# Two-layer trunk: differential attention, gated delta net and convolutional feed-forwards

A Trainium2 kernel in Tile, and a series of changes to it. Each change is traced through the code, then its result is given.

The kernel keeps 256 tokens of width 2048 in `x` and runs attention, a feed-forward, a gated delta net and a second feed-forward over it. `dense` and `dense_tok` stream weight chunks into the `raw` ring, split them into `whi` and `wlo` on the scalar and vector engines, and accumulate products in the two `dps` slots of PSUM. After every chunk `self.tick()` resumes each generator in `bg` once, so normalisation, attention weights and the delta-net work are written into the code between chunks. The order between engines follows from the bytes each instruction reads and writes, and each tag has a fixed number of slots that are granted in the order of first writes. In `gdn`, four blocks of four key heads share the `s4`, `lt`, `qkt` and `tmp` slots.

## The inputs

The reference program's inputs, by name, type and shape:

~~~text
x: float32 [1, 256, 2048]
mixer_norm: float32 [2, 2048]
ffn_norm: float32 [2, 2048]
diff_w_qkv: float32 [1, 2048, 6144]
diff_q_norm: float32 [1, 128]
diff_k_norm: float32 [1, 128]
diff_lambda_q1: float32 [1, 128]
diff_lambda_k1: float32 [1, 128]
diff_lambda_q2: float32 [1, 128]
diff_lambda_k2: float32 [1, 128]
diff_subln: float32 [1, 256]
diff_w_o: float32 [1, 2048, 2048]
gdn_w_in: float32 [1, 2048, 12352]
gdn_conv_w: float32 [1, 4, 8192]
gdn_A_log: float32 [1, 32]
gdn_dt_bias: float32 [1, 32]
gdn_norm: float32 [1, 128]
gdn_w_out: float32 [1, 4096, 2048]
ffn_w_up: float32 [2, 2048, 11008]
ffn_conv_w: float32 [2, 3, 11008]
ffn_conv_b: float32 [2, 11008]
ffn_w_down: float32 [2, 5504, 2048]
~~~

## The kernel

This version passes the check below.

~~~python
import math
from collections import deque
from contextlib import ExitStack
import concourse.bass as bass
import concourse.tile as tile
from concourse import mybir
F32 = mybir.dt.float32
F32R = mybir.dt.float32r
AF = mybir.ActivationFunctionType
ALU = mybir.AluOpType
AX = mybir.AxisListType
PSUM = bass.MemoryType.PSUM
DATA = mybir.DependencyInfo(mybir.DependencyClass.Sync, mybir.DependencyReason.DATA)
P = 128
T = 256
D = 2048
KD = D // P
EPS = 1e-6
CK = 4
WARM = 18
LNEXP = "natural_log_exp_and_others"
class Trunk:
    def __init__(self, ctx, tc):
        self.tc, self.nc = tc, tc.nc
        nc = self.nc
        self.bg = deque()
        self.cp = ctx.enter_context(tc.tile_pool(name="cp", bufs=1))
        self.wp = ctx.enter_context(tc.tile_pool(name="wp", bufs=2))
        self.sp = ctx.enter_context(tc.tile_pool(name="sp", bufs=2))
        self.dps = ctx.enter_context(tc.tile_pool(name="dps", bufs=2, space=PSUM))
        self.dr = ctx.enter_context(tc.tile_pool(name="dr", bufs=1, space=bass.MemoryType.DRAM))
        self.mps = ctx.enter_context(tc.tile_pool(name="mps", bufs=4, space=PSUM))
        self.ones = self.cp.tile([P, P], F32, tag="ones", name="ones")
        nc.vector.memset(self.ones, 1.0)
        self.eps = self.cp.tile([P, 1], F32, tag="eps", name="eps")
        nc.vector.memset(self.eps, EPS)
        self.x = self.cp.tile([P, KD, T], F32, tag="x", name="x")
        self.hs = self.cp.tile([P, KD * 2 * T], F32R, tag="h", name="h")
        self.h = self.rows(self.hs, KD)
        self.onesr = self.cp.tile([P, P], F32R, tag="onesr", name="onesr")
        nc.vector.tensor_copy(self.onesr, self.ones)
        self.squares = []
        self.ss = None
        self.stat = False
        nc.scalar.preload_act_table_set(LNEXP)
    def rows(self, t, n):
        return [t[:, k * 2 * T:(k + 1) * 2 * T].rearrange("p (i t) -> p i t", i=2) for k in range(n)]
    def mp(self):
        return self.mps.tile([P, 512], F32, tag="mp", name="mp")
    def spawn(self, gen):
        self.bg.append(gen)
    def tick(self):
        for g in list(self.bg):
            if next(g, self) is self:
                self.bg.remove(g)
    def weights(self, ap):
        nc = self.nc
        nk, n = ap.shape[1:]
        def tile_(tag, dt, bufs):
            t = self.wp.tile([P, CK * T], dt, tag=tag, name=tag, bufs=bufs)
            return t[:, :nk * n].rearrange("p (k n) -> p k n", n=n)
        raw, hi, lo = tile_("raw", F32, 4), tile_("whi", F32R, 4), tile_("wlo", F32R, 4)
        self.loaded = nc.sync.dma_start(raw, ap)
        self.cast = nc.scalar.copy(hi, raw)
        nc.vector.tensor_tensor(lo, raw, hi.bitcast(F32), ALU.subtract)
        return hi, lo
    def chunks(self, kt, ck, first=0):
        c = [(k, min(ck, kt - k)) for k in range(0, kt, ck)]
        return [(0, first), (first, c[0][1] - first)] + c[1:] if first else c
    def banks(self):
        return self.dps.tile([P, 2, 2 * T], F32, tag="ps", name="ps")
    def dense(self, w, kt, acts, tiles=2, lead=0, wide=True):
        nc = self.nc
        ps = self.banks()
        n = 2 * T if wide else T
        for k0, nk in self.chunks(kt, CK, lead):
            hi, lo = self.weights(w[:, k0:k0 + nk, :])
            steps = [(k, c) for k in range(nk) for c in range(tiles)]
            if k0 + nk == kt:
                steps = [(k, c) for c in range(tiles) for k in range(nk)]
            for k, c in steps:
                a = acts(k0 + k)
                first, last = k0 + k == 0, k0 + k == kt - 1
                s = slice(c * P, (c + 1) * P)
                nc.tensor.matmul(ps[:, c, :n], hi[:, k, s], self.turns(a[:, :n // T, :]), start=first, stop=False)
                nc.tensor.matmul(ps[:, c, :T], lo[:, k, s], self.turns(a[:, :1, :]), start=False, stop=last and wide)
                if not wide:
                    nc.tensor.matmul(ps[:, c, :T], hi[:, k, s], self.turns(a[:, 1:, :]), start=False, stop=last)
            self.tick()
        return ps
    def turns(self, a):
        return a.rearrange("p i (q j) -> p i j q", q=2)
    def halves(self, ps):
        return [ps[:, :, i * T:(i + 1) * T].rearrange("p c (j q) -> p c q j", q=2) for i in range(2)]
    def merge(self, ps, u, pool=None, scaled=True):
        nc = self.nc
        n = u.shape[1]
        main, small = self.halves(ps[:, :n])
        v = "p c (q j) -> p c q j"
        if pool is None:
            r = self.rstd.rearrange("p (q j) -> p q j", q=2).unsqueeze(1).to_broadcast([P, n, 2, P])
            nc.vector.tensor_tensor(u.rearrange(v, q=2), main, r, ALU.mult)
            return
        t = pool.tile([P, 2, T], F32, tag="mt", name="mt", bufs=2)[:, :n]
        nc.scalar.copy(t.rearrange(v, q=2), small)
        nc.vector.tensor_tensor(u.rearrange(v, q=2), main, t.rearrange(v, q=2), ALU.add)
        if scaled:
            self.scale(u)
    def scale(self, u):
        self.nc.vector.tensor_tensor(u, u, self.rstd.unsqueeze(1).to_broadcast([P, u.shape[1], T]), ALU.mult)
    def dense_tok(self, w, kt, acts):
        nc = self.nc
        ps = self.banks()
        for k0, nk in self.chunks(kt, CK // 2):
            hi, lo = self.weights(w[:, k0:k0 + nk, :])
            for k in range(nk):
                a = acts(k0 + k)
                first, last = k0 + k == 0, k0 + k == kt - 1
                for c in range(2):
                    ah, al = (a[:, i, c * P:(c + 1) * P] for i in range(2))
                    wh, wl = self.turns(hi[:, k:k + 1, :]), self.turns(lo[:, k:k + 1, :])
                    nc.tensor.matmul(ps[:, c, :], ah, wh, start=first, stop=False)
                    nc.tensor.matmul(ps[:, c, :], ah, wl, start=False, stop=False)
                    nc.tensor.matmul(ps[:, c, :], al, wh, start=False, stop=last)
            self.tick()
        return ps
    def h_acts(self, k):
        return self.h[k]
    def norm_tile(self, k, gcol):
        nc = self.nc
        xt = self.x[:, k, :]
        hi, lo = self.h[k][:, 0, :], self.h[k][:, 1, :]
        nc.scalar.mul(hi, xt, gcol)
        nc.vector.scalar_tensor_tensor(lo, xt, gcol, hi.bitcast(F32), ALU.mult, ALU.subtract)
        self.squares.append(k)
    def add_squares(self):
        nc = self.nc
        for k in self.squares:
            if self.ss is None:
                self.ss = self.sp.tile([P, T], F32, tag="ss", name="ss", bufs=1)
                nc.scalar.square(self.ss, self.x[:, k, :])
                continue
            sq = self.sp.tile([P, T], F32, tag="sq", name="sq", bufs=2)
            nc.scalar.square(sq, self.x[:, k, :])
            nc.vector.tensor_tensor(self.ss, self.ss, sq, ALU.add)
        self.squares = []
    def first_squares(self, pool):
        nc = self.nc
        s2 = pool.tile([P, 2, T], F32, tag="s2", name="s2")
        for k in range(0, KD, 2):
            q2 = s2 if k == 0 else pool.tile([P, 2, T], F32, tag="sq", name="q2", bufs=2)
            with self.tc.issue_after(self.cast.ins):
                nc.scalar.square(q2, self.x[:, k:k + 2, :])
            if k:
                nc.vector.tensor_tensor(s2, s2, q2, ALU.add)
            if k % 4:
                yield
        self.ss = self.sp.tile([P, T], F32, tag="ss", name="ss", bufs=1)
        nc.vector.tensor_tensor(self.ss, s2[:, 0, :], s2[:, 1, :], ALU.add)
        self.squares = []
    def norm_stat(self, wait=1, pool=None):
        nc = self.nc
        r = self.sp.tile([P, T + 2], F32, tag="rstd", name="rstd", bufs=1)
        self.rstd, self.rstdc = r[:, :T], r[:, T:]
        for _ in range(wait):
            yield
        if pool is not None:
            yield from self.first_squares(pool)
        self.add_squares()
        yield
        self.add_squares()
        ss, self.ss = self.ss, None
        ps = self.mp()
        nc.tensor.matmul(ps[:, :T], self.ones, ss, start=True, stop=True)
        for c in range(2):
            last = nc.tensor.matmul(
                ps[:, T + c:T + c + 1], ss[:, c * P:(c + 1) * P], self.ones[:, :1], start=True, stop=True)
        m = self.sp.tile([P, T + 2], F32, tag="sq", name="ms", bufs=2)
        nc.vector.tensor_scalar(m, ps[:, :T + 2], 1.0 / D, EPS, ALU.mult, ALU.add)
        with self.lnexp(last):
            self.root = nc.scalar.activation(r, m, AF.Ln)
            nc.scalar.activation(r, r, AF.Exp, scale=-0.5)
        nc.vector.tensor_tensor(m, m, r, ALU.mult)
        nc.vector.tensor_tensor(m, m, r, ALU.mult)
        nc.vector.tensor_scalar(m, m, -0.5, 1.5, ALU.mult, ALU.add)
        nc.vector.tensor_tensor(r, r, m, ALU.mult)
        self.stat = True
    def lnexp(self, inst):
        p = self.nc.scalar.preload_act_table_set(LNEXP)
        self.tc.add_manual_dep(p.ins, inst.ins.name, DATA)
        return self.tc.issue_after(p.ins)
    def conv(self, out, u, taps, bias):
        nc = self.nc
        n = len(taps)
        if bias is None:
            nc.scalar.mul(out, u, taps[n - 1])
        else:
            nc.scalar.activation(out, u, AF.Identity, bias=bias, scale=taps[n - 1])
        for j in range(1, n):
            nc.vector.scalar_tensor_tensor(
                out[:, j:], u[:, :T - j], taps[n - 1 - j], out[:, j:], ALU.mult, ALU.add)
    def rsqrt(self, out, ps, n):
        nc = self.nc
        nc.scalar.activation(out, ps, AF.Ln, bias=self.eps, scale=1.0 / n)
        nc.scalar.activation(out, out, AF.Exp, scale=-0.5)
    def split(self, out, a):
        self.nc.scalar.copy(out[:, 0], a)
        self.nc.vector.tensor_tensor(out[:, 1], a, out[:, 0].bitcast(F32), ALU.subtract)
    def total(self, out, parts):
        n = len(parts)
        for i, p in enumerate(parts):
            for j in range(2):
                last = self.nc.tensor.matmul(out, self.onesr, self.pairs(p[:, j]), start=i + j == 0, stop=i + j == n)
        return last
    def pairs(self, a):
        return a.rearrange("p c t -> p t c") if len(a.shape) == 3 else a.rearrange("p (c t) -> p t c", c=2)
    def apart(self, ps):
        return ps.rearrange("p (t c) -> p c t", c=2)
    def add_x(self, k, n, ps, wide=True):
        x = self.x[:, k:k + n, :].rearrange("p c (q j) -> p c q j", q=2)
        for part in self.halves(ps)[:1 + wide]:
            self.nc.vector.tensor_tensor(x, part, x, ALU.add)
    def add_out(self, blk, ps, done, wide=True):
        self.add_x(2 * blk, 2, ps, wide)
        if done:
            for c in range(2):
                done(2 * blk + c)
            self.add_squares()
    def project(self, w, kt, acts, done, final=False):
        n = KD // 2
        for b in range(n):
            ps = self.dense(w[b], kt, acts)
            if b < n - final:
                self.add_out(b, ps, done)
                continue
            for c in range(2):
                k = 2 * b + c
                self.add_x(k, 1, ps[:, c:c + 1])
                done(k)
    def ffn(self, w_up, w_down, nj, cols_ap, done, final=False):
        nc = self.nc
        self.spawn(self.norm_stat())
        with self.tc.tile_pool(name="fp", bufs=1) as fp:
            cols = fp.tile([P, 8 * nj + 64], F32, tag="fcols", name="fcols")[:, :8 * nj]
            cols = cols.rearrange("p (t h j) -> p t h j", t=4, h=2)
            nc.scalar.dma_start(cols, cols_ap)
            acts = []
            rows = self.rows(fp.tile([P, nj * 2 * T], F32R, tag="ac", name="ac"), nj)
            for j in range(nj):
                ps = self.dense(w_up[j], KD, self.h_acts)
                c = []
                u = fp.tile([P, 2, T], F32, tag="u", name="u", bufs=2)
                self.merge(ps, u, fp)
                for half in range(2):
                    o = fp.tile([P, T], F32, tag=f"cv{half}", name="cv", bufs=2)
                    c4 = [cols[:, t, half, j:j + 1] for t in range(4)]
                    self.conv(o, u[:, half, :], c4[:3], c4[3])
                    c.append(o)
                nc.scalar.activation(c[1], c[1], AF.Silu)
                a = c[0]
                nc.vector.tensor_tensor(a, c[0], c[1], ALU.mult)
                ac = rows[j]
                self.split(ac, a)
                acts.append(ac)
            self.project(w_down, nj, lambda k: acts[k], done, final)
    def attention(self, w_qk, w_v, w_o, nh, dist_ap, ident_ap, qg, kg, lvec, sub, start, done, lambda_init):
        nc, mp = self.nc, self.mp
        with self.tc.tile_pool(name="at", bufs=1) as at:
            self.spawn(self.norm_stat(4, at))
            qgs = at.tile([P, 1], F32, tag="qgs", name="qgs")
            subs = at.tile([P, 2], F32, tag="subs", name="subs")
            lp = at.tile([P, 2], F32, tag="lp", name="lp")
            nlam = at.tile([P, 1], F32, tag="nlam", name="nlam")
            dist = at.tile([P, 384], F32, tag="dist", name="dist")
            ident = at.tile([P, P], F32, tag="ident", name="ident")
            rng = [slice(0, P), slice(P, 384)]
            def prepare():
                for _ in range(5):
                    yield
                with self.tc.issue_after(self.loaded.ins):
                    nc.sync.dma_start(dist, dist_ap)
                    nc.sync.dma_start(ident, ident_ap)
                nc.vector.tensor_scalar(qgs, qg, P ** -0.5, None, ALU.mult)
                nc.vector.tensor_scalar(subs, sub, 1.0 - lambda_init, None, ALU.mult)
                for i in range(2):
                    nc.vector.tensor_tensor(
                        lp[:, i:i + 1], lvec[:, 2 * i:2 * i + 1], lvec[:, 2 * i + 1:2 * i + 2], ALU.mult)
                yield
                pl = mp()
                nc.tensor.matmul(pl[:, :2], self.ones, lp, start=True, stop=True)
                nc.scalar.activation(lp, pl[:, :2], AF.Exp)
                nc.vector.tensor_scalar(nlam, lp[:, 1:2], lp[:, 0:1], -lambda_init, ALU.subtract, ALU.add)
            self.spawn(prepare())
            def squares(r):
                sq = at.tile([P, 2, T], F32, tag="sq", name="sq", bufs=2)
                nc.scalar.square(sq, r)
                sp = at.tile([P, 2, 2, T], F32R, tag="sqp", name="sqp", bufs=3)
                self.split(sp, sq)
                return sp
            def normed(ps, gain):
                r = at.tile([P, 2, T], F32, tag="qkr", name="qkr", bufs=3)
                self.merge(ps, r, at, False)
                qn = at.tile([P, 2, T], F32, tag="qkn", name="qkn", bufs=4)
                def finish():
                    self.scale(r)
                    return squares(r)
                sq = finish() if self.stat else None
                def go(sq):
                    while not self.stat:
                        yield
                    sq = sq or finish()
                    yield
                    pn = mp()
                    self.total(pn, [sq])
                    ri = at.tile([P, 2, T], F32, tag="ri", name="ri", bufs=2)
                    self.rsqrt(ri, self.apart(pn), P)
                    nc.vector.scalar_tensor_tensor(qn, r, gain, ri, ALU.mult, ALU.mult)
                return qn, go(sq)
            def weigh(h, qn, kn, go, aT):
                yield from go
                yield
                slope = 2.0 ** (-8.0 * (h + 1) / nh)
                l = at.tile([P, 2, 2], F32, tag="l", name="l", bufs=2)
                pr = []
                for s in range(2):
                    sc = mp()
                    nc.tensor.matmul(sc[:, rng[0]], qn[:, s, :P], kn[:, s, :P], start=True, stop=True)
                    nc.tensor.matmul(sc[:, rng[1]], qn[:, s, P:], kn[:, s, :], start=True, stop=True)
                    t = at.tile([P, 384], F32, tag="sc", name="sc", bufs=4)
                    nc.vector.scalar_tensor_tensor(t, dist, -slope, sc[:, :384], ALU.mult, ALU.add)
                    nm = at.tile([P, 2], F32, tag="nm", name="nm", bufs=4)
                    for c in range(2):
                        nc.vector.tensor_reduce(nm[:, c:c + 1], t[:, rng[c]], AX.X, ALU.max, negate=True)
                        nc.scalar.activation(t[:, rng[c]], t[:, rng[c]], AF.Exp, bias=nm[:, c:c + 1],
                                             accum_out=l[:, s, c:c + 1])
                    pr.append(t)
                nc.vector.reciprocal(l, l)
                nc.vector.tensor_scalar(l[:, 1, :], l[:, 1, :], nlam, None, ALU.mult)
                for c in range(2):
                    a, b = pr[0][:, rng[c]], pr[1][:, rng[c]]
                    nc.vector.tensor_scalar(a, a, l[:, 0, c:c + 1], None, ALU.mult)
                    nc.vector.scalar_tensor_tensor(a, b, l[:, 1, c:c + 1], a, ALU.mult, ALU.add)
                yield
                yield
                pt = mp()
                for i in range(3):
                    nc.tensor.transpose(pt[:, i * P:(i + 1) * P], pr[0][:, i * P:(i + 1) * P], ident)
                nc.vector.tensor_copy(aT, pt[:, :384])
            outs = []
            def values(h, v, aT):
                yield
                po = mp()
                for e in range(2):
                    o = po[:, e * T:(e + 1) * T]
                    es = slice(e * P, (e + 1) * P)
                    nc.tensor.matmul(o, v[:, 0, es], aT[:, :T], start=True, stop=False)
                    nc.tensor.matmul(o[:, P:], v[:, 1, es], aT[:, T:], start=False, stop=True)
                sq = squares(po.rearrange("p (e t) -> p e t", e=2))
                yield
                pn = mp()
                self.total(pn[:, :T], [sq[:, :, e, :] for e in range(2)])
                ri = at.tile([P, 2, T], F32, tag="ri", name="ori", bufs=2)
                self.rsqrt(ri[:, 0, :].rearrange("p (c t) -> p c t", c=2), self.apart(pn[:, :T]), 2 * P)
                for e in range(2):
                    on = at.tile([P, T], F32, tag="on", name="on", bufs=2)
                    nc.vector.scalar_tensor_tensor(
                        on, po[:, e * T:(e + 1) * T], subs[:, e:e + 1], ri[:, 0, :], ALU.mult, ALU.mult)
                    ac = at.tile([P, 2, T], F32R, tag=f"ac{h}_{e}", name="ac")
                    self.split(ac, on)
                    outs.append(ac)
            aTs = []
            for h in range(nh):
                acts, lead = (self.h_acts, 0) if h else (start, 1)
                qn, go = normed(self.dense(w_qk[h], KD, acts, lead=lead), qgs)
                self.spawn(go)
                kn, go = normed(self.dense(w_qk[nh + h], KD, self.h_acts), kg)
                aT = at.tile([P, 384], F32, tag=f"aT{h}", name="aT")
                self.spawn(weigh(h, qn, kn, go, aT))
                aTs.append(aT)
            for h in range(0, nh, 2):
                pv = self.dense_tok(w_v[h // 2], KD, self.h_acts)
                v = at.tile([P, 2, 2 * T], F32, tag="v", name="v", bufs=2)
                for c in range(2):
                    nc.scalar.mul(v[:, c, :], pv[:, c, :], self.rstdc[:, c:c + 1])
                for i in range(2):
                    self.spawn(values(h + i, v[:, :, i * T:(i + 1) * T], aTs[h + i]))
            self.project(w_o, 2 * nh, lambda k: self.await_(outs, k), done)
    def await_(self, items, k):
        while len(items) <= k:
            self.tick()
        return items[k]
    def gdn(self, w_gate, w_in, w_z, w_out, nb, hb, gate_ap, const_ap, conv_col, ng, done):
        nc, tc, mp = self.nc, self.tc, self.mp
        nq = nb * hb
        nv = 2 * nq
        gh = min(2, hb)
        gv = 2 * gh
        with tc.tile_pool(name="gd", bufs=1) as gd:
            self.spawn(self.norm_stat())
            con = gd.tile([P, T], F32, tag="con", name="con")
            nc.sync.dma_start(con, const_ap[:, :T])
            ident, mask = con[:, :P], con[:, P:]
            early = gd.tile([P, 2 * T], F32, tag="qs", name="early", bufs=2)
            nc.sync.dma_start(early[:, :P], const_ap[:, T:])
            gp = gd.tile([P, 2, nv], F32, tag="gp", name="gp")
            nc.sync.dma_start(gp, gate_ap)
            TTs, Tas = [], []
            for i in range(2):
                TTs.append(gd.tile([P, 2 * gv, P], F32, tag=f"TT{i}", name="TT"))
                Tas.append(gd.tile([P, 2 * gv, 64], F32, tag=f"Ta{i}", name="Ta"))
                nc.gpsimd.memset(TTs[i], 0.0)
                nc.gpsimd.memset(Tas[i][:64], 0.0)
            quad = [slice(32 * s, 32 * s + 32) for s in range(4)]
            flat = "p i c -> p (i c)"
            gates = {}
            def lin(ps):
                u = gd.tile([P, 2, T], F32, tag="u", name="u", bufs=1)
                self.merge(ps, u)
                return u
            def convs(u, tiles):
                c = gd.tile([P, 2, T], F32, tag="cv", name="cv", bufs=4)
                for i in range(2):
                    self.conv(c[:, i, :], u[:, i, :], [conv_col(t, tiles[i]) for t in range(4)], None)
                nc.scalar.activation(c, c, AF.Silu)
                return c
            def keys(hq, c, cc, b0, res):
                sq = gd.tile([P, 2, T], F32, tag="qs", name="qs", bufs=2)
                nc.scalar.square(sq, c)
                sp = gd.tile([P, 2, 2, T], F32R, tag="qp", name="qp", bufs=1)
                self.split(sp, sq)
                def fetch():
                    d = gd.tile([P, 2, 384], F32, tag="lt", name="lt", bufs=hb)
                    nc.sync.dma_start(d, gates["rows"][2 * hq:2 * hq + 2, :].unsqueeze(0).to_broadcast([P, 2, 384]))
                    return d
                d = fetch() if "rows" in gates else None
                yield
                yield
                while "rows" not in gates:
                    yield
                if d is None:
                    d = fetch()
                    yield
                    yield
                gc = gates["col"]
                dv = d[:, :, :T].rearrange("p v (t c) -> p v t c", t=2)
                m4 = mask.unsqueeze(1).unsqueeze(1).to_broadcast([P, 2, 2, P])
                nc.vector.tensor_tensor(dv, dv, m4, ALU.add)
                pn = mp()
                with self.lnexp(self.total(pn, [sp])):
                    self.rsqrt(sq, self.apart(pn), 1)
                    for v in range(2):
                        for t, s in ((1, d[:, v, :P]), (0, d[:, v, P:])):
                            nc.scalar.activation(s, s, AF.Exp, bias=gc[:, t, 2 * hq + v:2 * hq + v + 1])
                nc.vector.tensor_tensor(c, c, sq, ALU.mult)
                q, k = c[:, 0, :], c[:, 1, :]
                yield
                yield
                prods = []
                for r in (k, q):
                    p = mp()
                    nc.tensor.matmul(p[:, :P], k[:, P:], r[:, P:], start=True, stop=True)
                    nc.tensor.matmul(p[:, P:384], k[:, :P], r, start=True, stop=True)
                    prods.append(p)
                lt = d
                qkt = gd.tile([P, 2, 384], F32, tag="qkt", name="qkt", bufs=hb)
                for v in range(2):
                    nc.vector.scalar_tensor_tensor(
                        qkt[:, v], prods[1][:, :384], P ** -0.5, d[:, v], ALU.mult, ALU.mult)
                    nc.vector.tensor_tensor(lt[:, v], prods[0][:, :384], d[:, v], ALU.mult)
                for v in range(2):
                    b = b0 + v
                    lv = lt[:, v, :T].rearrange("p (t c) -> p t c", t=2)
                    for r in quad:
                        nc.gpsimd.tensor_copy(
                            cc[r, :, 2 * b:2 * b + 2].rearrange("p c t -> p t c"), lv[r, :, r])
                    res.append((lt[:, v], qkt[:, v]))
            def invert(cc, lqs, inv):
                while len(lqs) < 2 * hb:
                    yield
                x = gd.tile([P, 32, 32], F32, tag="s4", name="X", bufs=3)
                nc.vector.transpose(x.rearrange(flat), cc.rearrange(flat))
                t = gd.tile([P, 32, 32], F32, tag="s4", name="Ti", bufs=3)
                nc.vector.tensor_scalar(t, x, -1.0, None, ALU.mult)
                nc.vector.memset(t.rearrange(flat)[:, ::33], 1.0)
                for j in range(1, 31):
                    m = 31 - j
                    tmp = gd.tile([P, T], F32, tag="tmp", name="tmp", bufs=1)
                    w = tmp[:, :m * j].rearrange("p (i c) -> p i c", c=j)
                    nc.vector.tensor_tensor(
                        w, x[:, j + 1:, j:j + 1].to_broadcast([P, m, j]),
                        t[:, j:j + 1, :j].to_broadcast([P, m, j]), ALU.mult)
                    nc.vector.tensor_tensor(t[:, j + 1:, :j], t[:, j + 1:, :j], w, ALU.subtract)
                    if j % 3:
                        yield
                ttc = gd.tile([P, 32, 32], F32, tag="s4", name="ttc", bufs=3)
                nc.vector.transpose(ttc.rearrange("p m i -> p i m"), t)
                tcc = gd.tile([P, 32, 32], F32, tag="s4", name="tcc", bufs=3)
                nc.vector.transpose(tcc.rearrange("p m c -> p c m"), t.rearrange("p i c -> p c i"))
                inv += [ttc, tcc]
            def levels(TT, Ta, lts, ttc, tcc, m0):
                nm = 2 * len(lts)
                ms = slice(m0, m0 + nm)
                lview = [lt[:, :T].rearrange("p (t c) -> p t c", t=2) for lt in lts]
                def small(n):
                    return mp()[:, :nm * n].rearrange("p (m c) -> p m c", m=nm)
                for s in (1, 3, 0, 2):
                    nc.gpsimd.tensor_copy(TT[quad[s], :, quad[s]], ttc[quad[s], ms, :])
                for s in range(2):
                    nc.gpsimd.tensor_copy(Ta[quad[s], :, quad[s]], tcc[quad[s], ms, :])
                pp = small(32)
                for m in range(nm):
                    for s in (0, 2):
                        nc.tensor.matmul(pp[quad[s + 1], m, :], lview[m // 2][quad[s], m % 2, quad[s + 1]],
                                         tcc[quad[s], m0 + m, :], start=True, stop=True)
                pc = gd.tile([P, 2 * gv, 32], F32, tag="pc", name="pc", bufs=2)
                nc.vector.tensor_copy(pc[quad[1]], pp[quad[1]])
                nc.scalar.copy(pc[quad[3]], pp[quad[3]])
                yield
                px, py = small(32), small(32)
                for m in range(nm):
                    for s in (2, 0):
                        nc.tensor.matmul(px[quad[s], m, :], pc[quad[s + 1], m, :], ttc[quad[s + 1], m0 + m, :],
                                         start=True, stop=True)
                    nc.tensor.matmul(py[quad[1], m, :], TT[quad[1], m, quad[1]], pc[quad[1], m, :],
                                     start=True, stop=True)
                nc.vector.tensor_scalar(Ta[quad[1], :, quad[0]], py[quad[1]], -1.0, None, ALU.mult)
                for s in (0, 2):
                    nc.scalar.mul(TT[quad[s], :, quad[s + 1]], px[quad[s]], -1.0)
                yield
                pq = small(64)
                for m in range(nm):
                    nc.tensor.matmul(pq[64:, m, :], lview[m // 2][:64, m % 2, 64:], Ta[:64, m, :], start=True, stop=True)
                nc.vector.tensor_copy(Ta[64:], pq[64:])
                yield
                pz = small(64)
                for m in range(nm):
                    nc.tensor.matmul(pz[:64, m, :], Ta[64:, m, :], TT[64:, m, 64:], start=True, stop=True)
                nc.vector.tensor_scalar(TT[:64, :, 64:], pz[:64], -1.0, None, ALU.mult)
            def to_tokens(c, vt, g, ready):
                yield
                yield
                p = mp()
                for t in range(2):
                    for i in range(2):
                        nc.tensor.transpose(p[:, (2 * t + i) * P:(2 * t + i + 1) * P], c[:, i, t * P:(t + 1) * P], ident)
                nc.scalar.copy(vt[:, :, g:g + 2, :], p.rearrange("p (t v c) -> p t v c", t=2, v=2))
                ready.append(g)
            def group(gi, gr, lqs, inv, vt, ready, zts, acts):
                TT, Ta = TTs[gi % 2], Tas[gi % 2]
                n = 2 * len(gr)
                while len(inv) < 2:
                    yield
                yield
                yield
                sub = lqs[2 * gr[0]:2 * gr[-1] + 2]
                yield from levels(TT, Ta, [lt for lt, _ in sub], *inv, 4 * gr[0])
                while len(ready) < len(gr):
                    yield
                yield
                def prod(terms):
                    p = mp().rearrange("p (v c) -> p v c", c=P)
                    for v in range(n):
                        for i, (l, r) in enumerate(terms):
                            nc.tensor.matmul(p[:, v, :], l(v), r[:, v, :], start=i == 0, stop=i == len(terms) - 1)
                    return p[:, :n, :]
                w0 = gd.tile([P, gv, P], F32, tag="w0", name="w0", bufs=1)
                w1, r1 = vt[:, 0], vt[:, 1]
                nc.scalar.copy(w0[:, :n, :], prod([(lambda v: TT[:, 2 * v + 1, :], vt[:, 0])]))
                yield
                yield
                p = prod([(lambda v: sub[v][0][:, T:], w0)])
                nc.vector.tensor_tensor(r1[:, :n, :], r1[:, :n, :], p, ALU.subtract)
                yield
                yield
                nc.scalar.copy(w1[:, :n, :], prod([(lambda v: TT[:, 2 * v, :], r1)]))
                s = gd.tile([P, 2, gv], F32, tag="os", name="os", bufs=2)
                os = []
                for t in range(2):
                    if t == 0:
                        o = prod([(lambda v: sub[v][1][:, P:T], w0)])
                    else:
                        yield
                        yield
                        o = prod([(lambda v: sub[v][1][:, T:], w0), (lambda v: sub[v][1][:, :P], w1)])
                    sq = gd.tile([P, gv, P], F32, tag="qs", name="osq", bufs=2)
                    nc.scalar.square(sq[:, :n, :], o)
                    last = nc.vector.tensor_reduce(s[:, t, :n], sq[:, :n, :], AX.X, ALU.add)
                    os.append(o)
                with self.lnexp(last):
                    self.rsqrt(s[:, :, :n], s[:, :, :n], P)
                while gi not in zts:
                    yield
                ys = []
                for t in range(2):
                    y = zts[gi][:, t]
                    for v in range(n):
                        nc.vector.scalar_tensor_tensor(
                            y[:, v, :], os[t][:, v, :], s[:, t, v:v + 1], y[:, v, :], ALU.mult, ALU.mult)
                    ys.append(y)
                yield
                yield
                yield
                for v0 in range(0, n, 2):
                    p = mp()
                    for i in range(2):
                        for t in range(2):
                            a = i * T + t * P
                            nc.tensor.transpose(p[:, a:a + P], ys[t][:, v0 + i, :], ident)
                    oc = gd.tile([P, 2, 2, T], F32R, tag="oc", name="oc", bufs=hb)
                    pv = p.rearrange("p (v t) -> p v t", v=2)
                    nc.scalar.mul(oc[:, :, 0, :], pv, ng)
                    nc.vector.scalar_tensor_tensor(
                        oc[:, :, 1, :], pv, ng, oc[:, :, 0, :].bitcast(F32), ALU.mult, ALU.subtract)
                    acts += [oc[:, i] for i in range(2)]
            def out(b, acts):
                for blk in range(KD // 2):
                    ps = self.dense(w_out[b * (KD // 2) + blk], 2 * hb, lambda k: self.await_(acts, k), wide=False)
                    self.add_out(blk, ps, done if b == nb - 1 else None, False)
            pg = self.dense(w_gate, KD, self.h_acts, tiles=1, wide=False)
            self.spawn(self.gates(gd, pg, nv, gp, ident, early, gates))
            pend = None
            for b in range(nb):
                heads = range(b * hb, (b + 1) * hb)
                cc = gd.tile([P, 32, 32], F32, tag="s4", name="Cc", bufs=3)
                nc.gpsimd.memset(cc, 0.0)
                lqs, inv, acts, zts, vts = [], [], [], {}, {}
                groups = [range(i, i + gh) for i in range(0, hb, gh)]
                plan = [("k", i) for i in range(hb)] + [("v", 0)] + [("z", g) for g in range(len(groups))]
                for op, i in plan + [("v", i) for i in range(1, hb)]:
                    if op == "k":
                        hq = heads[i]
                        c = convs(lin(self.dense(w_in[hq * 2], KD, self.h_acts, wide=False)), (hq, nq + hq))
                        self.spawn(keys(hq, c, cc, 2 * i, lqs))
                        if i == hb - 1:
                            self.spawn(invert(cc, lqs, inv))
                    elif op == "z":
                        gr = groups[i]
                        zt = zts[i] = gd.tile([P, 2, gv, P], F32, tag="vz", name="zt", bufs=4)
                        ps = self.dense_tok(w_z[heads[gr[0]] // 2], KD, self.h_acts)
                        for t in range(2):
                            nc.scalar.activation(zt[:, t].rearrange(flat), ps[:, t, :], AF.Silu,
                                                 scale=self.rstdc[:, t:t + 1])
                    else:
                        gi = i // gh
                        gr = groups[gi]
                        if i == gr[0]:
                            vt = gd.tile([P, 2, gv, P], F32, tag="vz", name="vt", bufs=4)
                            ready = []
                            self.spawn(group(gi, gr, lqs, inv, vt, ready, zts, acts))
                        hq = heads[i]
                        c = convs(lin(self.dense(w_in[hq * 2 + 1], KD, self.h_acts, wide=False)),
                                  (2 * nq + 2 * hq, 2 * nq + 2 * hq + 1))
                        self.spawn(to_tokens(c, vt, 2 * (i - gr[0]), ready))
                if pend:
                    out(*pend)
                pend = (b, acts)
            out(*pend)
    def gates(self, gd, pg, nv, gp, ident, early, res):
        nc, mp = self.nc, self.mp
        triu, rows = early[:, :P], early[:nv, P:]
        t0 = gd.tile([P, 4, 2, 64], F32, tag="vz", name="gt0", bufs=4)
        t1 = gd.tile([P, 4, 2, 64], F32, tag="vz", name="gt1", bufs=4)
        y, e, s, r, q = [t[:, :, :2 * nv] for t in (t0[:, 0], t0[:, 1], t0[:, 2], t0[:, 3], t1[:, 0])]
        w = t1[:, 1:3].rearrange("p a t c -> p a (t c)")
        lin = gd.tile([P, T], F32, tag="tmp", name="glin", bufs=1)
        self.merge(pg, lin.unsqueeze(1))
        yield
        pt = mp()[:, :4 * nv].rearrange("p (t h) -> p t h", t=2)
        for t in range(2):
            nc.tensor.transpose(pt[:, t, :], lin[:2 * nv, t * P:(t + 1) * P], ident[:2 * nv, :2 * nv])
        for t in range(2):
            nc.vector.tensor_scalar(y[:, t, :nv], pt[:, t, :nv], -1.0, None, ALU.mult)
            nc.vector.tensor_tensor(y[:, t, nv:], pt[:, t, nv:], gp[:, 1, :], ALU.add)
        nc.vector.scalar_tensor_tensor(e, y, -1.0, y, ALU.mult, ALU.min)
        nc.scalar.activation(e, e, AF.Exp)
        nc.vector.tensor_scalar(r, e, 2.0, None, ALU.add)
        nc.vector.reciprocal(r, r)
        nc.vector.tensor_tensor(s, e, r, ALU.mult)
        nc.vector.tensor_tensor(r, s, s, ALU.mult)
        nc.vector.tensor_scalar(q, r, 1.0 / 15, None, ALU.mult)
        for k in range(13, 1, -2):
            nc.vector.scalar_tensor_tensor(q, q, 1.0 / k, r, ALU.add, ALU.mult)
        nc.vector.scalar_tensor_tensor(q, q, 1.0, s, ALU.add, ALU.mult)
        nc.vector.tensor_scalar(y, y, 0.0, None, ALU.max)
        nc.vector.scalar_tensor_tensor(q, q, 2.0, y, ALU.mult, ALU.add)
        a = gd.tile([P, nv], F32, tag="ga", name="ga")
        with self.tc.issue_after(self.root.ins):
            nc.scalar.activation(a, gp[:, 0, :], AF.Exp)
        nc.gpsimd.memset(w, 0.0)
        for t in range(2):
            nc.vector.scalar_tensor_tensor(w[:, t, :nv], q[:, t, nv:], -1.0, a, ALU.mult, ALU.mult)
        yield
        yield
        yield
        pc = mp()[:, :2 * nv].rearrange("p (t h) -> p t h", t=2)
        nc.tensor.matmul(pc[:, 0, :], triu, w[:, 0, :nv], start=True, stop=True)
        nc.tensor.matmul(pc[:, 1, :], triu, w[:, 1, :nv], start=True, stop=False)
        nc.tensor.matmul(pc[:, 1, :], self.ones, w[:, 0, :nv], start=False, stop=True)
        col = gd.tile([P, 2, nv], F32, tag="gc", name="gc")
        nc.vector.scalar_tensor_tensor(col, pc, -1.0, q[:, :, :nv], ALU.mult, ALU.subtract)
        pr = mp()[:, :T]
        nc.tensor.matmul(pr[:, :P], w[:, 0, :], triu, start=True, stop=True)
        nc.tensor.matmul(pr[:, P:], w[:, 0, :], self.ones, start=True, stop=False)
        nc.tensor.matmul(pr[:, P:], w[:, 1, :], triu, start=False, stop=True)
        nc.scalar.copy(rows[:, P:], pr[:nv])
        nc.scalar.copy(rows[:, :P], pr[:nv, P:])
        res["rows"] = self.dr.tile([nv, 384], F32, tag="grow", name="grow")
        nc.sync.dma_start(res["rows"], rows)
        res["col"] = col
NH = 8
NJ = 43
NQ = 16
NB, HB = 4, 4
NV = 2 * NQ
def _tiles(a):
    return a.reshape(-1, P).T
def _layout(inputs):
    import numpy as np
    f = np.float32
    x = {k: np.asarray(v) for k, v in inputs.items()}
    col = [
        _tiles(x["mixer_norm"].reshape(-1)), _tiles(x["ffn_norm"].reshape(-1)),
        _tiles(x["diff_q_norm"][0]), _tiles(x["diff_k_norm"][0]),
        _tiles(x["diff_lambda_q1"][0]), _tiles(x["diff_lambda_k1"][0]),
        _tiles(x["diff_lambda_q2"][0]), _tiles(x["diff_lambda_k2"][0]),
        _tiles(x["diff_subln"][0]), _tiles(x["gdn_norm"][0]),
        _tiles(x["gdn_conv_w"].reshape(-1)),
    ]
    def blocks(w, kt, starts):
        w = w.reshape(kt, P, -1)
        return np.stack([np.concatenate([w[:, :, a:a + n] for a, n in s], 2) for s in starts]).transpose(0, 2, 1, 3)
    def pairs(n):
        return [[(T * i, T)] for i in range(n)]
    kd, vd, ff = NQ * P, NV * P, NJ * P
    wi = x["gdn_w_in"][0]
    gin = []
    for h in range(NQ):
        gin += [[(h * P, P), (kd + h * P, P)], [(2 * kd + h * T, T)]]
    gz = [[(2 * kd + vd + h * T, 2 * T)] for h in range(0, NQ, 2)]
    go = x["gdn_w_out"][0].reshape(NB, 2 * HB, P, D // T, T).transpose(0, 3, 2, 1, 4)
    up = [[(j * P, P), (ff + j * P, P)] for j in range(NJ)]
    q, k = np.arange(P)[:, None], np.arange(T)[None]
    dist = []
    for t, n in ((0, P), (1, T)):
        d = np.abs(q + t * P - k[:, :n]).astype(f)
        d[k[:, :n] // 64 > (q + t * P) // 64] = 1e30
        dist.append(d)
    i = np.arange(P)
    later = i[None] >= i[:, None]
    m = np.where(later, f(0), f(-1e30))
    const = [np.eye(P), m, later]
    fcols = [
        np.concatenate([_tiles(x["ffn_conv_w"][i].reshape(-1)), _tiles(x["ffn_conv_b"][i])], 1).reshape(P, 4, 2, NJ)
        for i in range(2)]
    def turned(w):
        return w.reshape(*w.shape[:-1], T, 2).swapaxes(-1, -2).reshape(w.shape)
    out = {
        "x": x["x"][0].T.reshape(KD, P, T).transpose(1, 0, 2),
        "cols": np.concatenate(col, 1),
        "w_qk": blocks(x["diff_w_qkv"][0], KD, pairs(2 * NH)),
        "w_v": turned(blocks(x["diff_w_qkv"][0], KD, [[(2 * NH * T + T * h, 2 * T)] for h in range(0, NH, 2)])),
        "w_o": blocks(x["diff_w_o"][0], 2 * NH, pairs(D // T)),
        "dist": np.concatenate(dist, 1),
        "fcols0": fcols[0],
        "fcols1": fcols[1],
        "w_up0": blocks(x["ffn_w_up"][0], KD, up),
        "w_down0": blocks(x["ffn_w_down"][0], NJ, pairs(D // T)),
        "w_gate": np.pad(wi[:, 2 * kd + 2 * vd:], ((0, 0), (0, P - 2 * NV))).reshape(KD, P, P).transpose(1, 0, 2),
        "w_in": blocks(wi, KD, gin),
        "w_z": turned(blocks(wi, KD, gz)),
        "w_out": go.reshape(NB * (D // T), P, 2 * HB, T),
        "gate": np.broadcast_to(np.stack([x["gdn_A_log"][0], x["gdn_dt_bias"][0]]), (P, 2, NV)),
        "const": np.concatenate(const, 1).astype(f),
        "w_up1": blocks(x["ffn_w_up"][1], KD, up),
        "w_down1": blocks(x["ffn_w_down"][1], NJ, pairs(D // T)),
    }
    return {k: np.ascontiguousarray(v) for k, v in out.items()}
def trunk_kernel(tc, a, out):
    nc = tc.nc
    with ExitStack() as ctx:
        t = Trunk(ctx, tc)
        n = a["cols"].shape[1]
        cols = t.cp.tile([P, n], F32, tag="cols", name="cols")
        nc.sync.dma_start(cols[:, :KD], a["cols"][:, :KD])
        parts = t.chunks(KD, CK, 1)
        def load():
            if parts:
                k, n = parts.pop(0)
                nc.sync.dma_start(t.x[:, k:k + n, :], a["x"][:, k:k + n, :])
        load()
        pos = [0]
        warm = t.mp()
        for _ in range(WARM):
            nc.tensor.matmul(warm[:, :P], t.onesr, t.onesr, start=True, stop=True)
        def take(n):
            pos[0] += n
            return cols[:, pos[0] - n:pos[0]]
        def one(c, i):
            return c[:, i:i + 1]
        mixer, ffn = take(2 * KD), take(2 * KD)
        qg, kg, lvec, sub, ng = take(1), take(1), take(4), take(2), take(1)
        gconv = take(4 * 4 * NQ)
        def then(gain, layer):
            return lambda k: t.norm_tile(k, one(gain, layer * KD + k))
        starts = [k for k, _ in parts]
        begun = []
        def start(k):
            if len(begun) <= k:
                if k == 0 or k in starts:
                    load()
                if k == KD - 1:
                    with tc.issue_after(t.loaded.ins):
                        nc.sync.dma_start(cols[:, KD:], a["cols"][:, KD:])
                then(mixer, 0)(k)
                begun.append(k)
            return t.h[k]
        t.attention(a["w_qk"], a["w_v"], a["w_o"], NH, a["dist"], a["const"][:, :P], qg, kg, lvec, sub, start, then(ffn, 0),
                    0.8 - 0.6 * math.exp(-0.3 * 0))
        t.ffn(a["w_up0"], a["w_down0"], NJ, a["fcols0"], then(mixer, 1))
        t.gdn(a["w_gate"], a["w_in"], a["w_z"], a["w_out"], NB, HB, a["gate"], a["const"],
              lambda tap, tile_: one(gconv, tap * 4 * NQ + tile_), ng, then(ffn, 1))
        t.ffn(a["w_up1"], a["w_down1"], NJ, a["fcols1"],
              lambda k: nc.sync.dma_start(out[:, k, :], t.x[:, k, :]), final=True)
def kernel(**inputs):
    import concourse.bacc as bacc
    from concourse.bass_utils import run_bass_kernel_spmd
    arrays = _layout(inputs)
    nc = bacc.Bacc("TRN2", target_bir_lowering=False, num_devices=1)
    aps = {k: nc.dram_tensor(k, v.shape, mybir.dt.from_np(v.dtype), kind="ExternalInput").ap()
           for k, v in arrays.items()}
    out = nc.dram_tensor("out", (P, KD, T), F32, kind="ExternalOutput").ap()
    with tile.TileContext(nc, schedule_with_timeline_sim=True) as tc:
        trunk_kernel(tc, aps, out)
    r = run_bass_kernel_spmd(nc, [arrays], core_ids=[0]).results[0]["out"]
    return r.transpose(1, 0, 2).reshape(1, D, T).transpose(0, 2, 1)
~~~

## The check

Each version is built for the chip and then run in the instruction-level simulator with its race detector on. The run must end, and the outputs must be finite and agree with the reference within bounds. A version can fail by a data race (a PSUM bank conflict among them), a semaphore race, a deadlock, NaN or inf, wrong values, a read of memory that it has not written, or a refusal by the build. The simulator fills memory that was never written with NaN and refuses most reads of bytes that still belong to an earlier tile. Tile gives a tile its slot at its first write; tiles of one tag take their slots in the order in which the code first writes them, while other ready work may be reordered; a deadlock over slots is found when the kernel is built.

## Change 1, to the kernel above

~~~diff
--- before.py
+++ after.py
@@ -490,7 +490,7 @@
                         w, x[:, j + 1:, j:j + 1].to_broadcast([P, m, j]),
                         t[:, j:j + 1, :j].to_broadcast([P, m, j]), ALU.mult)
                     nc.vector.tensor_tensor(t[:, j + 1:, :j], t[:, j + 1:, :j], w, ALU.subtract)
-                    if j % 3:
+                    if True:
                         yield
                 ttc = gd.tile([P, 32, 32], F32, tag="s4", name="ttc", bufs=3)
                 nc.vector.transpose(ttc.rearrange("p m i -> p i m"), t)
~~~

The change makes `invert` yield after every step of its substitution loop, where it used to skip the yield at every third step. Two things are to be checked: whether the three `s4` slots suffice for `Ti`, `ttc`, `tcc` and the next block's `Cc` in the order of their first writes, and whether each `group` still finds `inv` complete before `levels` reads it.

A `"k"` or `"v"` op ticks 4 times and a `"z"` op 8 times, so a block's plan has 48 ticks. The last `keys` is spawned after tick 16 and appends on its fifth resume, so `invert` starts its loop on tick 21. With 30 yields, `ttc` and `tcc` are written on tick 51. Block 0 has no `pend`, so block 1's `nc.gpsimd.memset(cc, 0.0)` follows tick 48 directly. The first writes of `s4` run `Cc`, `X`, `Ti`, block 1's `Cc`, `ttc`, `tcc`.

Of the three slots, block 1's `Cc` takes the one of the first `Cc`, and `ttc` takes the one of `X`. `tcc` then waits on block 1's `Cc`, `Ti` and `ttc`. `Ti` is read by the very transpose that writes `tcc`. `ttc` is read by the `px` matmuls, which need `pc`, made from `tcc`. Block 1's `Cc` is freed by the transpose into block 1's `X`, and that `X` queues behind `tcc`. The circle is closed.

`group` tests `while len(inv) < 2`, so it reads no partial `inv`; its instructions are only left waiting.

Verdict: it deadlocks.

Result: the version deadlocked.

~~~text
DeadlockException: Deadlock detected!
Tile lt_12402 (needed by I-12403, InstDMACopy from kernel.py::433) is waiting for a slot of tag 'lt' (without tag= or offset=, a tile's tag is its name) of pool 'gd' (bufs=4); all of that tag's slots are held by lt_10711, lt_10882, lt_11053, lt_11225.
Tile tcc_12264 (needed by I-12265, InstStreamTranspose from kernel.py::498) is waiting for a slot of tag 's4' of pool 'gd' (bufs=3); all of that tag's slots are held by Cc_12163, Ti_11382, ttc_12262.
Tile qp_12682 (needed by I-12683, InstTensorCopy from kernel.py::207) is waiting for a slot of tag 'qp' (without tag= or offset=, a tile's tag is its name) of pool 'gd' (bufs=1); all of that tag's slots are held by qp_12399.
[cut]
~~~

## Change 2, to the kernel above

~~~diff
--- before.py
+++ after.py
@@ -73,7 +73,7 @@
         nc = self.nc
         ps = self.banks()
         n = 2 * T if wide else T
-        for k0, nk in self.chunks(kt, CK, lead):
+        for k0, nk in self.chunks(kt, CK):
             hi, lo = self.weights(w[:, k0:k0 + nk, :])
             steps = [(k, c) for k in range(nk) for c in range(tiles)]
             if k0 + nk == kt:
@@ -266,7 +266,7 @@
     def attention(self, w_qk, w_v, w_o, nh, dist_ap, ident_ap, qg, kg, lvec, sub, start, done, lambda_init):
         nc, mp = self.nc, self.mp
         with self.tc.tile_pool(name="at", bufs=1) as at:
-            self.spawn(self.norm_stat(4, at))
+            self.spawn(self.norm_stat(7, at))
             qgs = at.tile([P, 1], F32, tag="qgs", name="qgs")
             subs = at.tile([P, 2], F32, tag="subs", name="subs")
             lp = at.tile([P, 2], F32, tag="lp", name="lp")
@@ -490,7 +490,7 @@
                         w, x[:, j + 1:, j:j + 1].to_broadcast([P, m, j]),
                         t[:, j:j + 1, :j].to_broadcast([P, m, j]), ALU.mult)
                     nc.vector.tensor_tensor(t[:, j + 1:, :j], t[:, j + 1:, :j], w, ALU.subtract)
-                    if j % 3:
+                    if True:
                         yield
                 ttc = gd.tile([P, 32, 32], F32, tag="s4", name="ttc", bufs=3)
                 nc.vector.transpose(ttc.rearrange("p m i -> p i m"), t)
~~~

The change makes `dense` ignore `lead`, starts attention's `norm_stat` after seven ticks instead of four, and makes `invert` yield at every step. Two things are to be checked: whether the `qkr` and `sqp` rings hold every tile that waits until `self.stat` is set, and whether the `s4` slots can be granted in the order in which `invert` and the next block's `Cc` first write them.

With `chunks(kt, CK)` every attention `dense` over 16 rows has 4 ticks. `norm_stat(7, at)` yields through tick 7, `first_squares` yields on ticks 8 to 11, and `self.stat` is set on tick 13. The projections ending on ticks 4, 8 and 12 leave three `r` tiles waiting, and `qkr` has `bufs=3`. On tick 13 their `finish` calls write three `sqp` tiles into three slots, and tick 14 reads them in `self.total`. The fourth projection ends on tick 16, so both rings hold.

In `gdn` a block's plan has 48 ticks, and the last `keys` appends on tick 21. With 30 yields `invert` writes `ttc` and `tcc` on tick 51, after block 1's `Cc` memset at tick 48. That `Cc` takes the slot of block 0's `Cc`, `ttc` takes that of `X`, and `Ti` keeps the third.

`tcc` waits. `Ti` is freed only by the transpose into `tcc`; `ttc` only by `px`, which needs `pc` made from `tcc`; the new `Cc` only by block 1's `X`, first written after `tcc`. No slot can be released.

Verdict: it deadlocks.

Result: the version deadlocked.

~~~text
DeadlockException: Deadlock detected!
Tile lt_12396 (needed by I-12397, InstDMACopy from kernel.py::433) is waiting for a slot of tag 'lt' (without tag= or offset=, a tile's tag is its name) of pool 'gd' (bufs=4); all of that tag's slots are held by lt_10705, lt_10876, lt_11047, lt_11219.
Tile tcc_12258 (needed by I-12259, InstStreamTranspose from kernel.py::498) is waiting for a slot of tag 's4' of pool 'gd' (bufs=3); all of that tag's slots are held by Cc_12157, Ti_11376, ttc_12256.
Tile qp_12676 (needed by I-12677, InstTensorCopy from kernel.py::207) is waiting for a slot of tag 'qp' (without tag= or offset=, a tile's tag is its name) of pool 'gd' (bufs=1); all of that tag's slots are held by qp_12393.
[cut]
~~~

## Change 3, to the kernel above

~~~diff
--- before.py
+++ after.py
@@ -59,7 +59,7 @@
         def tile_(tag, dt, bufs):
             t = self.wp.tile([P, CK * T], dt, tag=tag, name=tag, bufs=bufs)
             return t[:, :nk * n].rearrange("p (k n) -> p k n", n=n)
-        raw, hi, lo = tile_("raw", F32, 4), tile_("whi", F32R, 4), tile_("wlo", F32R, 4)
+        raw, hi, lo = tile_("raw", F32, 3), tile_("whi", F32R, 4), tile_("wlo", F32R, 4)
         self.loaded = nc.sync.dma_start(raw, ap)
         self.cast = nc.scalar.copy(hi, raw)
         nc.vector.tensor_tensor(lo, raw, hi.bitcast(F32), ALU.subtract)
@@ -148,7 +148,7 @@
         nc = self.nc
         s2 = pool.tile([P, 2, T], F32, tag="s2", name="s2")
         for k in range(0, KD, 2):
-            q2 = s2 if k == 0 else pool.tile([P, 2, T], F32, tag="sq", name="q2", bufs=2)
+            q2 = s2 if k == 0 else pool.tile([P, 2, T], F32, tag="q2", name="q2", bufs=2)
             with self.tc.issue_after(self.cast.ins):
                 nc.scalar.square(q2, self.x[:, k:k + 2, :])
             if k:
@@ -429,7 +429,7 @@
                 sp = gd.tile([P, 2, 2, T], F32R, tag="qp", name="qp", bufs=1)
                 self.split(sp, sq)
                 def fetch():
-                    d = gd.tile([P, 2, 384], F32, tag="lt", name="lt", bufs=hb)
+                    d = gd.tile([P, 2, 384], F32, tag="d", name="d", bufs=2)
                     nc.sync.dma_start(d, gates["rows"][2 * hq:2 * hq + 2, :].unsqueeze(0).to_broadcast([P, 2, 384]))
                     return d
                 d = fetch() if "rows" in gates else None
@@ -461,12 +461,12 @@
                     nc.tensor.matmul(p[:, :P], k[:, P:], r[:, P:], start=True, stop=True)
                     nc.tensor.matmul(p[:, P:384], k[:, :P], r, start=True, stop=True)
                     prods.append(p)
-                lt = d
+                lt = gd.tile([P, 2, 384], F32, tag="lt", name="lt", bufs=hb)
                 qkt = gd.tile([P, 2, 384], F32, tag="qkt", name="qkt", bufs=hb)
                 for v in range(2):
+                    nc.vector.tensor_tensor(lt[:, v], prods[0][:, :384], d[:, v], ALU.mult)
                     nc.vector.scalar_tensor_tensor(
                         qkt[:, v], prods[1][:, :384], P ** -0.5, d[:, v], ALU.mult, ALU.mult)
-                    nc.vector.tensor_tensor(lt[:, v], prods[0][:, :384], d[:, v], ALU.mult)
                 for v in range(2):
                     b = b0 + v
                     lv = lt[:, v, :T].rearrange("p (t c) -> p t c", t=2)
@@ -512,7 +512,7 @@
                     for s in (0, 2):
                         nc.tensor.matmul(pp[quad[s + 1], m, :], lview[m // 2][quad[s], m % 2, quad[s + 1]],
                                          tcc[quad[s], m0 + m, :], start=True, stop=True)
-                pc = gd.tile([P, 2 * gv, 32], F32, tag="pc", name="pc", bufs=2)
+                pc = gd.tile([P, 2 * gv, 32], F32, tag="tmp", name="pc", bufs=1)
                 nc.vector.tensor_copy(pc[quad[1]], pp[quad[1]])
                 nc.scalar.copy(pc[quad[3]], pp[quad[3]])
                 yield
~~~

The change cuts `raw` to three slots, gives `q2` its own tag, splits `lt` from a two-slot `d`, writes `lt` before `qkt`, and puts `pc` in the single `tmp` slot. Two things are to be checked: whether one group's `pc` can be released when another group's `pc` waits for `tmp`, and whether two `d` slots cover all `keys` generators holding a fetched tile.

`invert` ends on tick 41 of a block's 48, and both groups enter `levels` on tick 43. Group 0 writes its `pc` after the last `tmp` of `invert` has been read; group 1's `pc` then waits for `tmp`, its `pp` holding one of four `mp` banks. Group 0's `pc` is read only by its `px` and `py` matmuls on tick 44. They take two banks, since `pp` of group 0 and the bank of `to_tokens` are freed by plain copies. They need nothing of group 1, so the `tmp` slot passes on.

`gates` sets `rows` on tick 5 of block 0, before the first `keys` resumes. Every `keys` therefore fetches `d` on its first resume and reads it last on its fifth. A new `keys` comes every four ticks and the older one resumes first, so one head's products precede the next fetch in code order, and two slots cover them. The `lt` tiles of block 0 are last read on ticks 49 and 55; block 1's first and third `lt` writes fall on ticks 57 and 65. A `raw` tile is read only by its copy and subtract, so three slots circulate. The `raw` slot given up returns 4 KiB per partition, which is what `gd` gains by `d` less `pc` and what `at` gains by `q2`, so both pools still fit.

Verdict: it passes the check.

Result: the version passed the check.

## Change 4, on top of change 3

~~~diff
--- before.py
+++ after.py
@@ -490,7 +490,7 @@
                         w, x[:, j + 1:, j:j + 1].to_broadcast([P, m, j]),
                         t[:, j:j + 1, :j].to_broadcast([P, m, j]), ALU.mult)
                     nc.vector.tensor_tensor(t[:, j + 1:, :j], t[:, j + 1:, :j], w, ALU.subtract)
-                    if j % 3:
+                    if True:
                         yield
                 ttc = gd.tile([P, 32, 32], F32, tag="s4", name="ttc", bufs=3)
                 nc.vector.transpose(ttc.rearrange("p m i -> p i m"), t)
@@ -512,7 +512,7 @@
                     for s in (0, 2):
                         nc.tensor.matmul(pp[quad[s + 1], m, :], lview[m // 2][quad[s], m % 2, quad[s + 1]],
                                          tcc[quad[s], m0 + m, :], start=True, stop=True)
-                pc = gd.tile([P, 2 * gv, 32], F32, tag="tmp", name="pc", bufs=1)
+                pc = gd.tile([P, 2 * gv, 32], F32, tag="pc", name="pc", bufs=2)
                 nc.vector.tensor_copy(pc[quad[1]], pp[quad[1]])
                 nc.scalar.copy(pc[quad[3]], pp[quad[3]])
                 yield
~~~

The change makes `invert` yield after every step and gives `pc` its own tag with two slots again. Two things are to be checked: whether the `gd` tiles fit in SBUF together with the `cp`, `wp` and `sp` pools, and whether `ttc` and `tcc` can get their `s4` slots given when the next block's `Cc` is first written.

`gd` is opened while `cp`, `wp` and `sp` are held. Per partition and without padding, `cp` takes 51,496 bytes (`h` 32,768, `x` 16,384, `cols` 1,316, the rest 1,028), `wp` 45,056 in 11 tiles, and `sp` 4,120. The Trainium skill's page "SBUF — State Buffer" gives 208 KiB after the DMA scratch, so 112,320 bytes remain.

In KiB, `gd` asks for `vz` 16, `oc` 16, `lt`, `qkt` and `s4` 12 each, both `TT` 8, `cv` 8, `d` 6, `qs`, `qp` and both `Ta` 4 each, `u` and `w0` 2 each, `con` and `tmp` 1 each, and `pc` 2. With 704 bytes for `gp`, `gc`, `ga` and `os` that is 113,344 bytes, 1,024 more than remain.

The yields hold a second fault: `ttc` and `tcc` move to tick 51, behind block 1's `Cc` at tick 48, so `Cc`, `Ti` and `ttc` hold the three `s4` slots that `tcc` needs. Slots are granted in scheduling, after `trunk_kernel` returns, so the missing space is met first.

Verdict: the build refuses it.

Result: the version was refused by the build.

~~~text
ValueError: Not enough space for pool "gd" with 110.6875 kb per partition, max_allocated=0 in MemoryType.SB. There was 109.40625 kb per partition left
  Pool allocated at kernel.py:398
  line 833, in kernel: trunk_kernel(tc, aps, out)
  line 780, in trunk_kernel: with ExitStack() as ctx:
~~~

## Change 5, to the kernel above

~~~diff
--- before.py
+++ after.py
@@ -17,7 +17,7 @@
 KD = D // P
 EPS = 1e-6
 CK = 4
-WARM = 18
+WARM = 13
 LNEXP = "natural_log_exp_and_others"
 class Trunk:
     def __init__(self, ctx, tc):
@@ -34,7 +34,8 @@
         nc.vector.memset(self.ones, 1.0)
         self.eps = self.cp.tile([P, 1], F32, tag="eps", name="eps")
         nc.vector.memset(self.eps, EPS)
-        self.x = self.cp.tile([P, KD, T], F32, tag="x", name="x")
+        self.gx = self.cp.tile([P, KD + KD * T], F32, tag="x", name="x")
+        self.x = self.gx[:, KD:].rearrange("p (k t) -> p k t", t=T)
         self.hs = self.cp.tile([P, KD * 2 * T], F32R, tag="h", name="h")
         self.h = self.rows(self.hs, KD)
         self.onesr = self.cp.tile([P, P], F32R, tag="onesr", name="onesr")
@@ -55,25 +56,47 @@
                 self.bg.remove(g)
     def weights(self, ap):
         nc = self.nc
-        nk, n = ap.shape[1:]
+        n = ap.shape[-1]
+        m = math.prod(ap.shape[1:])
         def tile_(tag, dt, bufs):
-            t = self.wp.tile([P, CK * T], dt, tag=tag, name=tag, bufs=bufs)
-            return t[:, :nk * n].rearrange("p (k n) -> p k n", n=n)
+            t = self.wp.tile([P, CK * T], dt, tag=tag, name=tag, bufs=bufs)[:, :m]
+            if len(ap.shape) == 4:
+                return t.rearrange("p (b k n) -> p b k n", n=n, b=ap.shape[1])
+            return t.rearrange("p (k n) -> p k n", n=n)
         raw, hi, lo = tile_("raw", F32, 4), tile_("whi", F32R, 4), tile_("wlo", F32R, 4)
         self.loaded = nc.sync.dma_start(raw, ap)
         self.cast = nc.scalar.copy(hi, raw)
         nc.vector.tensor_tensor(lo, raw, hi.bitcast(F32), ALU.subtract)
         return hi, lo
-    def chunks(self, kt, ck, first=0):
-        c = [(k, min(ck, kt - k)) for k in range(0, kt, ck)]
-        return [(0, first), (first, c[0][1] - first)] + c[1:] if first else c
+    def chunks(self, kt, ck):
+        return [(k, min(ck, kt - k)) for k in range(0, kt, ck)]
+    def firsts(self):
+        return [(0, 1), (1, 1)] + self.chunks(KD, 2)[1:]
+    def dense_two(self, w, acts):
+        nc = self.nc
+        ps = [self.banks(), self.banks()]
+        w = w.rearrange("b p k n -> p b k n")
+        for k0, nk in self.firsts():
+            for k in range(nk):
+                acts(k0 + k)
+            hi, lo = self.weights(w[:, :, k0:k0 + nk, :])
+            for b in range(2):
+                for c in range(2):
+                    s = slice(c * P, (c + 1) * P)
+                    for k in range(nk):
+                        a = acts(k0 + k)
+                        first, last = k0 + k == 0, k0 + k == KD - 1
+                        nc.tensor.matmul(ps[b][:, c, :], hi[:, b, k, s], self.turns(a), start=first, stop=False)
+                        nc.tensor.matmul(ps[b][:, c, :T], lo[:, b, k, s], self.turns(a[:, :1, :]), start=False, stop=last)
+            self.tick()
+        return ps
     def banks(self):
         return self.dps.tile([P, 2, 2 * T], F32, tag="ps", name="ps")
-    def dense(self, w, kt, acts, tiles=2, lead=0, wide=True):
+    def dense(self, w, kt, acts, tiles=2, wide=True):
         nc = self.nc
         ps = self.banks()
         n = 2 * T if wide else T
-        for k0, nk in self.chunks(kt, CK, lead):
+        for k0, nk in self.chunks(kt, CK):
             hi, lo = self.weights(w[:, k0:k0 + nk, :])
             steps = [(k, c) for k in range(nk) for c in range(tiles)]
             if k0 + nk == kt:
@@ -275,7 +298,7 @@
             ident = at.tile([P, P], F32, tag="ident", name="ident")
             rng = [slice(0, P), slice(P, 384)]
             def prepare():
-                for _ in range(5):
+                for _ in range(9):
                     yield
                 with self.tc.issue_after(self.loaded.ins):
                     nc.sync.dma_start(dist, dist_ap)
@@ -370,10 +393,10 @@
                     outs.append(ac)
             aTs = []
             for h in range(nh):
-                acts, lead = (self.h_acts, 0) if h else (start, 1)
-                qn, go = normed(self.dense(w_qk[h], KD, acts, lead=lead), qgs)
+                pq, pk = (None, None) if h else self.dense_two(w_qk[:2], start)
+                qn, go = normed(pq or self.dense(w_qk[2 * h], KD, self.h_acts), qgs)
                 self.spawn(go)
-                kn, go = normed(self.dense(w_qk[nh + h], KD, self.h_acts), kg)
+                kn, go = normed(pk or self.dense(w_qk[2 * h + 1], KD, self.h_acts), kg)
                 aT = at.tile([P, 384], F32, tag=f"aT{h}", name="aT")
                 self.spawn(weigh(h, qn, kn, go, aT))
                 aTs.append(aT)
@@ -755,9 +778,9 @@
     def turned(w):
         return w.reshape(*w.shape[:-1], T, 2).swapaxes(-1, -2).reshape(w.shape)
     out = {
-        "x": x["x"][0].T.reshape(KD, P, T).transpose(1, 0, 2),
+        "x": np.concatenate([col[0][:, :KD], x["x"][0].T.reshape(KD, P, T).transpose(1, 0, 2).reshape(P, KD * T)], 1),
         "cols": np.concatenate(col, 1),
-        "w_qk": blocks(x["diff_w_qkv"][0], KD, pairs(2 * NH)),
+        "w_qk": blocks(x["diff_w_qkv"][0], KD, [[(T * (h + i), T)] for h in range(NH) for i in (0, NH)]),
         "w_v": turned(blocks(x["diff_w_qkv"][0], KD, [[(2 * NH * T + T * h, 2 * T)] for h in range(0, NH, 2)])),
         "w_o": blocks(x["diff_w_o"][0], 2 * NH, pairs(D // T)),
         "dist": np.concatenate(dist, 1),
@@ -781,12 +804,12 @@
         t = Trunk(ctx, tc)
         n = a["cols"].shape[1]
         cols = t.cp.tile([P, n], F32, tag="cols", name="cols")
-        nc.sync.dma_start(cols[:, :KD], a["cols"][:, :KD])
-        parts = t.chunks(KD, CK, 1)
+        parts = t.firsts()
         def load():
             if parts:
                 k, n = parts.pop(0)
-                nc.sync.dma_start(t.x[:, k:k + n, :], a["x"][:, k:k + n, :])
+                s = slice(KD + k * T if k else 0, KD + (k + n) * T)
+                nc.sync.dma_start(t.gx[:, s], a["x"][:, s])
         load()
         pos = [0]
         warm = t.mp()
@@ -810,8 +833,8 @@
                     load()
                 if k == KD - 1:
                     with tc.issue_after(t.loaded.ins):
-                        nc.sync.dma_start(cols[:, KD:], a["cols"][:, KD:])
-                then(mixer, 0)(k)
+                        nc.sync.dma_start(cols, a["cols"])
+                then(t.gx[:, :KD], 0)(k)
                 begun.append(k)
             return t.h[k]
         t.attention(a["w_qk"], a["w_v"], a["w_o"], NH, a["dist"], a["const"][:, :P], qg, kg, lvec, sub, start, then(ffn, 0),
~~~

The change computes the first query and key projections together in `dense_two`, loads `x` and its gains through `gx` in smaller parts, reorders `w_qk`, and lowers `WARM`. Two things are to be checked: whether each row that `first_squares` reads has its load earlier in the code, and whether the two `ps` tiles accumulate independently and free their `dps` slots for the next `dense`.

`firsts()` gives nine chunks, rows 0 and 1 and then seven pairs, and `dense_two` ticks after each. The first `load()` brings the 16 gains and row 0; `start(k)` for k = 0, 1, 2, 4, …, 12 issues the next part. `first_squares` reads rows 0–3, 4–7, 8–11 and 12–15 on ticks 5 to 8, when rows through 9, 11, 13 and 15 have been issued. Tick 9 clears `self.squares` after `start(15)`, so no row is added twice. `start(15)` also loads `cols`, and `prepare` reads `qg` on tick 10.

Each `ps` tile is two PSUM banks, so every `(b, c)` pair accumulates in its own bank. `start=first` is true only for row 0, and the Trainium skill's page "PSUM — Partial Sum Buffer" confines its clearing to the bank written. `merge` with `scaled` false needs no `rstd` and writes two of three `qkr` slots, so both `dps` slots can be released to head 1's projections. Those read `w_qk[2 * h]` and `w_qk[2 * h + 1]`, matching the reordered blocks.

Verdict: it passes the check.

Result: the version passed the check.

## Change 6, to the kernel above

~~~diff
--- before.py
+++ after.py
@@ -512,7 +512,7 @@
                     for s in (0, 2):
                         nc.tensor.matmul(pp[quad[s + 1], m, :], lview[m // 2][quad[s], m % 2, quad[s + 1]],
                                          tcc[quad[s], m0 + m, :], start=True, stop=True)
-                pc = gd.tile([P, 2 * gv, 32], F32, tag="pc", name="pc", bufs=2)
+                pc = gd.tile([P, 2 * gv, 32], F32, tag="tmp", name="pc", bufs=1)
                 nc.vector.tensor_copy(pc[quad[1]], pp[quad[1]])
                 nc.scalar.copy(pc[quad[3]], pp[quad[3]])
                 yield
@@ -550,7 +550,6 @@
                 n = 2 * len(gr)
                 while len(inv) < 2:
                     yield
-                yield
                 yield
                 sub = lqs[2 * gr[0]:2 * gr[-1] + 2]
                 yield from levels(TT, Ta, [lt for lt, _ in sub], *inv, 4 * gr[0])
~~~

The change moves `pc` into the single-slot `tmp` tag and removes one `yield` that `group` makes before calling `levels`. Two things are to be checked: whether each `pc` can be released to the next `tmp` user when both groups' `levels` interleave, and whether the earlier `levels` call still finds `ttc`, `tcc`, `TT` and `Ta` written and free for its use.

`invert` writes `ttc` and `tcc` on tick 41 of a block's 48. Group 1 is spawned after tick 40, so both groups pass `while len(inv) < 2` on tick 41 and enter `levels` on tick 42. There the code writes group 0's `pc`, then group 1's; the `px` and `py` matmuls of group 0 follow on tick 43. Group 1's `pc` waits for the `tmp` slot, and its `pp` keeps one of four `mp` banks. Group 0's copies free its own `pp`, so its `px` and `py` get banks, read its `pc` and need nothing of group 1. The slot then passes on. The next `tmp` user is the next block's `invert`, from that block's tick 21.

`inv += [ttc, tcc]` stands after both transposes, so `levels` on tick 42 reads tiles already written in code order. Block 0 last reads `TT` for `w1` by tick 57 and `Ta` for `pz` on tick 45. Block 1 first overwrites `TTs[gi % 2]` and `Tas[gi % 2]` on its own tick 42, 90 ticks from block 0's start.

Verdict: it passes the check.

Result: the version passed the check.

## Change 7, on top of change 5

~~~diff
--- before.py
+++ after.py
@@ -289,7 +289,7 @@
     def attention(self, w_qk, w_v, w_o, nh, dist_ap, ident_ap, qg, kg, lvec, sub, start, done, lambda_init):
         nc, mp = self.nc, self.mp
         with self.tc.tile_pool(name="at", bufs=1) as at:
-            self.spawn(self.norm_stat(4, at))
+            self.spawn(self.norm_stat(7, at))
             qgs = at.tile([P, 1], F32, tag="qgs", name="qgs")
             subs = at.tile([P, 2], F32, tag="subs", name="subs")
             lp = at.tile([P, 2], F32, tag="lp", name="lp")
~~~

The change makes attention's `norm_stat` wait seven ticks instead of four before it runs `first_squares`. Two things are to be checked: whether the `qkr`, `sq` and `sqp` rings hold every projection tile that waits for `self.stat`, and whether `first_squares` and the following `add_squares` calls put each row of `x` into `ss` exactly once.

`dense_two` has nine ticks and each later `dense` in the head loop four. `norm_stat(7, at)` yields through tick 7, `first_squares` yields on ticks 8 to 11, tick 12 writes `ss`, and tick 13 sets `self.stat`. Only head 0's query and key wait, in two of three `qkr` slots. On tick 13 their `finish` calls write two `sqp` tiles; head 1's query ends with that tick and takes the third slot of both rings. Tick 14 reads the first two in `self.total` and writes their `qn`, and the next projection ends on tick 17, so every ring has a slot in code order. A `sq` or `q2` tile is read only by its split or add, so two `sq` slots circulate.

`first_squares` steps k = 0, 2, …, 14 over pairs, which covers 16 rows once. All `start` calls precede tick 9, and `self.squares = []` runs on tick 12, so both `add_squares` calls find an empty list. The next `norm_tile`, and `add_x` as the next writer of `x`, come only in `self.project(w_o, ...)`.

Verdict: it passes the check.

Result: the version passed the check.
